# A change to a kernel

A Trainium2 kernel in raw Bass. Each change is traced through the code before it is run; then its result is given, and at the end why.

## The inputs

From the reference program:

~~~python
D_MODEL = 1024
BATCH = 1
SEQ = 512
DEPTH = 1
DN_HEADS = 4
DN_HEAD_DIM = 128
DN_WIDTH = DN_HEADS * DN_HEAD_DIM
CONV_WIDTH = 4
CHUNK = 64
SWA_HEADS = 8
SWA_KV_HEADS = 2
SWA_GROUP = SWA_HEADS // SWA_KV_HEADS
SWA_HEAD_DIM = 64
SWA_WIDTH = SWA_HEADS * SWA_HEAD_DIM
SWA_KV_WIDTH = SWA_KV_HEADS * SWA_HEAD_DIM
WINDOW = 128
MIX_WIDTH = DN_WIDTH + SWA_WIDTH
IN_SIZES = (3 * DN_WIDTH, DN_WIDTH, DN_HEADS, DN_HEADS, SWA_WIDTH, SWA_KV_WIDTH, SWA_KV_WIDTH)
IN_COLS = sum(IN_SIZES)
N_EXPERTS = 32
TOP_K = 4
D_FF = D_MODEL
SWIGLU_ALPHA = 1.702
SWIGLU_LIMIT = 7.0
MOE_BLOCK = 128
EPS = 1e-6
NEG = -1e30
DEPTH_2 = 2
N_MIXERS = 2
N_Q_HEADS = 8
N_KV_HEADS = 2
HEAD_DIM = D_MODEL // N_Q_HEADS
Q_PER_KV = N_Q_HEADS // N_KV_HEADS
ROT_DIM = HEAD_DIM // 4
ROPE_THETA = 500000.0
BLOCK = 128
D_RNN = 3 * D_MODEL // 2
N_RNN_BLOCKS = 16
RNN_BLOCK_W = D_RNN // N_RNN_BLOCKS
CONV_W = 4
CONV_LEFT = 2
LRU_C = 8.0
D_FF_2 = 4 * D_MODEL
DN_ALPHA = (2.0 * DEPTH_2) ** 0.25
def setup_inputs(seed=0):
    out = dict(first_inputs(seed))
    for name, value in second_inputs(seed + 1).items():
        if name != "x":
            out[name + "_2"] = value
    return out
def setup_inputs(seed=0):
    import zlib
    import numpy as np
    out = dict(_drawn_inputs(seed))
    spreads = {}
    factors = {'norm1_w': 4.923,
     'dn_norm_w': 6.085,
     'q_norm_w': 8.0,
     'k_norm_w': 8.0,
     'sinks': 102.767,
     'norm2_w': 3.078,
     'b_router': 3.99,
     'b_up': 8.0,
     'b_down': 48.4,
     'attn_sinks_2': 64.0,
     'rnn_conv_b_2': 3.176,
     'rnn_b_a_2': 59.2,
     'rnn_b_x_2': 23.728}
    for name, (base, spread) in spreads.items():
        noise = np.random.default_rng([zlib.crc32(name.encode()), seed]).standard_normal(out[name].shape)
        drawn = base * np.exp(spread * noise) if base else spread * noise
        out[name] = jnp.asarray(drawn.astype(out[name].dtype))
    for name, factor in factors.items():
        out[name] = (out[name] * factor).astype(out[name].dtype)
    return out
~~~

## The kernel

This version passes the check below. Parts that the changes do not touch are left out, as marked.

~~~python
from contextlib import ExitStack
import numpy as np
import concourse.bass as bass
from concourse import mybir
ALU = mybir.AluOpType
ACT = mybir.ActivationFunctionType
AX_X = mybir.AxisListType.X
F32 = mybir.dt.float32
BF16 = mybir.dt.bfloat16
I32 = mybir.dt.int32
U32 = mybir.dt.uint32
P = 128
T = 512
TT = T // P
D = 1024
KT = D // P
CH = 512
DH, DD = 4, 128
C = 64
NC = T // C
NS = DH * NC
SH, SG, SD = 8, 2, 64
SQ = SH // SG
E, TOPK = 32, 4
UNIT = 32
UNITS = (6, 5) + (4,) * 3 + (3,) * 9 + (2,) * 13 + (1,) * 4 + (0,)
QUADS = tuple((u + 1) // 2 for u in UNITS)
QBASE = tuple(sum(QUADS[:r]) for r in range(E))
NQ = sum(QUADS)
RANKS = (14, 15, 0, 27, 28, 16, 1, 29, 17, 2, 30, 3, 18, 4, 19, 5, 20, 6, 21, 7, 22, 8, 23, 9, 24, 10, 25, 11, 12, 26, 13)
BLK = 2 * UNIT
MAXO = 64
LROWS = E * T + P
DUMMY = 2 * T * TOPK * 2
FAR = 65536.0
ALPHA, LIMIT = 1.702, 7.0
EPS, NEG = 1e-6, -1e30
QH, KH, HD = 8, 2, 128
QK = QH // KH
ROT = HD // 4
RW, RB = 96, 16
LRU_C = 8.0
LN_EPS = 1e-5
DN_ALPHA = 4.0 ** 0.25
def constants():
    k = {}
    k["ident"] = np.eye(P, dtype=np.float32)
    r = np.arange(P)
    same = (r[:, None] // C) == (r[None, :] // C)
    k["upper"] = (same & (r[:, None] <= r[None, :])).astype(np.float32)
    k["upstrict"] = (r[:, None] < r[None, :]).astype(np.float32)
    k["lowstrict"] = (same & (r[:, None] > r[None, :])).astype(np.float32)
    low = same & (r[:, None] > r[None, :])
# ... lines 54 to 60 stand in the diff
    valid = (rel >= 0) & (rel < P)
    tab = np.where(valid[:, None, :], -slopes[None, :, None] * rel[:, None, :], NEG).astype(np.float32)
    k["swbias"] = np.ascontiguousarray(tab.reshape(P, SH * 2 * P))
    m = np.zeros((P, TT, 3 * P), np.float32)
    kj = np.arange(3 * P)[None, :]
    for b in range(TT):
        kpos = b * P - P + kj
        ok = (np.abs(r[:, None] + P - kj) <= P) & (kpos >= 0) & (kpos < T)
        m[:, b] = np.where(ok, 0.0, NEG)
    k["gqbias"] = m.reshape(P, TT * 3 * P)
    inv = 500000.0 ** (-np.arange(0, ROT, 2, dtype=np.float32) / ROT)
    ang = (np.arange(T, dtype=np.float32)[:, None] * inv[None, :].astype(np.float32)).astype(np.float32)
    cs = np.stack([np.cos(ang), np.sin(ang)], 0).astype(np.float32)
    k["rope"] = np.ascontiguousarray(cs.reshape(2, TT, P, ROT // 2).transpose(2, 1, 0, 3)).reshape(P, -1)
    k["iota32"] = np.broadcast_to(np.arange(E, dtype=np.float32), (P, E)).copy()
    tok = np.arange(TT)[None, :, None] * P + r[:, None, None]
    pairs = np.stack([np.broadcast_to(tok, (P, TT, TOPK)), tok * TOPK + np.arange(TOPK)[None, None, :]], -1)
    y = 2 * pairs[..., 1:]
    k["pairs"] = np.ascontiguousarray(np.concatenate([pairs[..., 0:1], y, y + 1], -1).astype(np.int32).reshape(P, -1))
    k["pmod"] = (r % E).astype(np.float32)[:, None].copy()
    row = np.zeros(256, np.float32)
    row[0:NQ + 1] = 2 * UNIT * np.arange(NQ + 1)
    row[64:128] = np.arange(64)
    row[128:160] = 2 * UNIT * np.array(QBASE)
    row[160:192] = UNIT * np.array(UNITS)
    rc = np.tile(row, (P, 1))
    rc[:, 240] = (r // UNIT) % 2 - 2
    k["route"] = rc
    k["pairsf"] = np.ascontiguousarray((pairs + np.array([0, 1])).astype(np.float32).reshape(P, 16, 2).transpose(0, 2, 1).reshape(P, 32))
    return k
def build(nc, A, out, dbg=None):
    ctx = ExitStack()
    sems = {}
    def S(name):
        if name not in sems:
            sems[name] = ctx.enter_context(nc.semaphore(name))
        return sems[name]
    with ctx:
        ctx.enter_context(nc.allow_non_contiguous_dma(reason="small vectors laid along the partitions"))
        def sb(name, shape, dt=F32):
# ... lines 101 to 107 left out
        stage = sb("stage", [P, D])
# ... lines 109 to 112 left out
        ident = sb("ident", [P, P])
# ... lines 114 to 116 left out
        ones = sb("ones", [P, P])
        small = sb("small", [P, 256])
# ... lines 119 to 124 left out
        ps = ctx.enter_context(nc.psum_tensor("ps", [P, 8, CH], F32))
        scratch = slots[:, 2:6].rearrange("p s k n -> p (s k n)")
        scratch0 = slots[:, 0:4].rearrange("p s k n -> p (s k n)")
# ... lines 128 to 134 left out
        def load(sp, s, src, dst=None):
# ... lines 136 to 160 left out
        def sp_constants(sp, first):
# ... lines 162 to 167 left out
            for name, t in (("ident", ident), ("upper", upper), ("upstrict", upstrict), ("lowstrict", lowstrict)):
# ... lines 169 to 191 left out
        def ada_first_pe(pe):
# ... lines 193 to 200 left out
            for j in range(4):
                ins = pe.matmul(ps[:, j], ones[0:1, :], ada_b0[:, j * CH:(j + 1) * CH], start=False, stop=True)
# ... lines 203 to 211 left out
        def ada_pool(g):
            g.memset(epsc[:, 0:1], EPS * DD)
            g.memset(epsc[:, 1:2], EPS)
# ... lines 215 to 217 left out
            g.memset(ones[:], 1.0).then_inc(S("ones_ready"), 1)
        def norm1_dve(v):
# ... lines 220 to 227 left out
            for t in range(TT):
                dst = (stage, tmp)[t % 2]
# ... lines 230 to 269 left out
        def ada_c_act(a):
            a.activation(cT[:, 1], cT[:, 1], ACT.Silu)
            a.drain()
            a.copy(ada_pick, ident[0:8, 0:8].unsqueeze(2).broadcast_to([8, 8, 32]))
# ... lines 274 to 302 left out
        def mod_load(sp, key, scale_at, shift_at, gate_at, norm=None):
# ... lines 304 to 307 left out
        def rms_scales_dve(v, key):
            for t in range(TT):
                v.tensor_tensor_reduce(stage[:], X[:, t], X[:, t], 1.0, 0.0, ALU.mult, ALU.add, small[:, t:t + 1])
                v.drain()
            v.tensor_scalar(small[:, 4:8], small[:, 0:4], 1.0 / D, EPS, ALU.mult, ALU.add).then_inc(S("var"), 1)
            v.wait_ge(S("sd"), before("sd", key) + 1)
            v.reciprocal(small[:, 0:4], small[:, 8:12])
            v.drain()
        def rms_scales_act(a, key):
            a.wait_ge(S("var"), before("var", key) + 1)
            a.activation(small[:, 8:12], small[:, 4:8], ACT.Sqrt).then_inc(S("sd"), 1)
        def norm_dve(v, key):
# ... lines 320 to 324 left out
            with v.Fori(0, TT) as t:
                v.wait_ge(S("stage_free"), t + 1 + before("stage_free", key))
                v.wait_ge(S("h2_tile"), t + 1)
                v.scalar_tensor_tensor(stage[:], X[:, t], small[:, bass.ds(t, 1)], modA[:], ALU.mult, ALU.mult)
                v.drain()
                v.tensor_tensor(stage[:], stage[:], modB[:], ALU.add).then_inc(S("stage_ready"), 1)
        def turn_pe(pe, key, staged=1):
            pe.nop().then_inc(S("stage_free"), 1)
            with pe.Fori(0, TT // staged) as i:
                for j in range(staged):
                    t = i * staged + j
                    src = (stage, tmp)[j]
                    pe.wait_ge(S("stage_ready"), t + 1 + before("stage_ready", key))
                    pe.wait_ge(S("turned_out"), t + 1 + before("turned_out", key))
                    for k in range(KT):
                        ins = pe.transpose(ps[:, 6 + k // 4, (k % 4) * P:(k % 4 + 1) * P], src[:, k * P:(k + 1) * P], ident[:])
# ... lines 341 to 350 left out
        wab = sb("wab", [P, KT, 2 * DH])
# ... lines 352 to 378 left out
                    else:
                        pe.wait_ge(S("z_read" if i == 4 else "sw_read"), t + 1)
                    for k in range(KT):
                        ins = pe.matmul(ps[:, t, 0:cols], hT[:, k, t * P:(t + 1) * P], slots[:, s, k, 0:cols], start=k == 0, stop=k == KT - 1)
                    ins.then_inc(S("product"), 1)
                pe.drain().then_inc(freed[s], 1)
            pe.wait_ge(S("proj_in"), 80)
            for u in range(TT):
                for k in range(KT):
                    ins = pe.matmul(ps[:, 4, u * 8:(u + 1) * 8], hT[:, k, u * P:(u + 1) * P], wab[:, k], start=k == 0, stop=k == KT - 1)
            ins.then_inc(S("product_ab"), 1)
        def proj_dve(v):
            v.wait_ge(S("proj_in"), 80)
            v.nop().then_inc(S("bank_free"), 4)
            for j in range(12):
                u, y = ps[:, j % 4], stage[:, (j % 2) * CH:(j % 2 + 1) * CH]
                v.wait_ge(S("product"), before("product", "q") + j + 1)
                if j >= 2:
                    v.wait_ge(S("conv_silu"), j - 1)
                v.tensor_scalar(y, u, convw[:, j, 3:4], None, ALU.mult)
                for w in (2, 1, 0):
                    v.drain()
                    ins = v.scalar_tensor_tensor(y[:, 3 - w:], u[:, 0:T - 3 + w], convw[:, j, w:w + 1], y[:, 3 - w:], ALU.mult, ALU.add)
                ins.then_inc(S("conv_ready"), 1)
                v.drain().then_inc(S("bank_free"), 1)
            for t in range(TT):
                v.wait_ge(S("product"), before("product", "q") + 16 + t + 1)
                v.tensor_copy(swtok[:, t, 0:CH], ps[:, t]).then_inc(S("sw_read"), 1)
            for t in range(TT):
                v.wait_ge(S("product"), before("product", "q") + 20 + t + 1)
                v.tensor_copy(swtok[:, t, CH:768], ps[:, t, 0:256])
        def proj_act(a):
            for j in range(12):
                a.wait_ge(S("conv_ready"), j + 1)
                a.activation(qkvT[:, j], stage[:, (j % 2) * CH:(j % 2 + 1) * CH], ACT.Silu).then_inc(S("conv_silu"), 1)
            for t in range(TT):
                a.wait_ge(S("product"), before("product", "q") + 12 + t + 1)
                a.activation(mixed[:, t, 0:CH], ps[:, t], ACT.Silu).then_inc(S("z_read"), 1)
        def pairs4(at):
            return scratch0[:, at:at + 2048].rearrange("p (h u n) -> p h u n", h=DH, u=TT)
# ... lines 419 to 424 stand in the diff
        vn = [flatH[:, CH * j:CH * (j + 1)].rearrange("p (h d) -> p h d", h=DH) for j in (2, 3)]
        st = [flatH[:, CH * j:CH * (j + 1)].rearrange("p (h d) -> p h d", h=DH) for j in (4, 5)]
        sdec = flatH[:, CH * 6:CH * 7].rearrange("p (h d) -> p h d", h=DH)
        er = [stage[:, CH * j:CH * (j + 1)] for j in range(2)]
        consts16 = sb("consts16", [P, 16])
        g_s = sb("g_s", [P, 80])
        cdec = sb("cdec", [P, NS])
        a_pre, a_abs, b_pre, beta, g_ = (g_s[:, 16 * j:16 * (j + 1)] for j in range(5))
# ... lines 433 to 439 stand in the diff
            return ap.rearrange("p (h u) -> p h u", h=DH)
        def bc(ap, n):
            return ap.unsqueeze(2).broadcast_to([P, ap.shape[1], n])
        def rows4(m):
            return dmask[:, m].unsqueeze(1).broadcast_to([P, TT, P])
        def bank4(b):
            return ps[:, b].rearrange("p (u n) -> p u n", u=TT)
        def half(n):
            return slice(C * (n % 2), C * (n % 2) + C)
# ... lines 449 to 455 stand in the diff
                    pe.wait_ge(S("sys_made"), 2 * h - 2)
                for u in range(TT):
                    kt = qkvT[:, 4 + h, u * P:(u + 1) * P]
                    pe.matmul(ps[:, 2 + h % 2, u * P:(u + 1) * P], kt, kt, start=True, stop=True)
                    ins = pe.matmul(ps[:, 6 - h % 2, u * P:(u + 1) * P], kt, qkvT[:, h, u * P:(u + 1) * P], start=True, stop=True)
                ins.then_inc(S("kk_ps"), 1)
            def sums(h):
                pe.wait_ge(S("gm_ready"), h + 1)
                if h >= 2:
                    pe.wait_ge(S("decay_sum"), h - 1)
                    pe.wait_ge(S("decays"), 2 * h - 3)
                pe.matmul(ps[:, h % 2], ones[:], gm[:, h].rearrange("p u n -> p (u n)"), start=True, stop=True).then_inc(S("gsum_ps"), 1)
            def turn_system(h):
                pe.wait_ge(S("sys_made"), 2 * h + 1)
                if h:
                    pe.wait_ge(S("sysT_out"), h)
                for u in range(TT):
                    pe.matmul(ps[:, 7, u * P:(u + 1) * P], sysA[:, h, u], ident[:], start=True, stop=False)
# ... lines 474 to 489 stand in the diff
                    sums(h + 2)
                turn_system(h)
                if h + 2 < DH:
                    products(h + 2)
            def residual(i):
                if i < 4:
                    pe.wait_ge(S("inv_begun"), i + 1)
                else:
                    pe.wait_ge(S("inv_out"), i - 3)
                if i >= 2:
                    pe.wait_ge(S("q_out"), i - 1)
                for u in range(TT):
                    ins = pe.matmul(ps[:, i % 2, u * P:(u + 1) * P], sysT[:, i % 4, u], inv[:, i % 4, u], start=True, stop=True)
                ins.then_inc(S("q_ps"), 1)
            def correction(i):
                pe.wait_ge(S("q_out"), i + 1)
                if i:
                    pe.wait_ge(S("inv_out"), i)
                for u in range(TT):
                    if i < NSLOT - 4:
                        pe.matmul(ps[:, 2, u * P:(u + 1) * P], invT[:, i % 4, u], qsb[i % 2][:, u], start=True, stop=True)
                    ins = pe.matmul(ps[:, 3, u * P:(u + 1) * P], qsb[i % 2][:, u], invT[:, i % 4, u], start=True, stop=True)
                ins.then_inc(S("inv_ps"), 1)
            def turn_kv(u):
                if u:
                    pe.wait_ge(S("k_out"), u)
                    pe.wait_ge(S("v_out"), u)
                for h in range(DH):
                    pe.transpose(ps[:, 4, h * P:(h + 1) * P], qkvT[:, 4 + h, u * P:(u + 1) * P], ident[:])
                    ins = pe.transpose(ps[:, 5, h * P:(h + 1) * P], qkvT[:, 8 + h, u * P:(u + 1) * P], ident[:])
                ins.then_inc(S("kv_ps"), 1)
            pe.wait_ge(S("sys_made"), 6)
            for n in range(2):
                ada_pe(pe, n)
            for i in range(NSLOT):
                residual(i)
                if i:
                    correction(i - 1)
                else:
                    pe.wait_ge(S("sys_made"), 8)
# ... lines 530 to 534 left out
            for u in range(TT):
                for h in range(DH):
                    ins = pe.matmul(ps[:, 2 + u, h * P:(h + 1) * P], kbt[:, h, u], invT[:, h, u], start=True, stop=True)
                ins.then_inc(S("kv_ps"), 1)
            def from_v(u):
                for h in range(DH):
                    ins = pe.matmul(ps[:, u % 2, h * DD:(h + 1) * DD], invT[:, h, u], vbt[:, h, u], start=h == 0, stop=False)
                return ins
            from_v(0)
            for i in range(NSLOT + 2, NSLOT + 4):
                ada_pe(pe, i)
            pe.wait_ge(S("v_out"), 2 * TT)
            for n in range(NC):
                u, r = n // 2, half(n)
                cols = slice(u * P + C * (n % 2), u * P + C * (n % 2) + C)
                ob = 3 + u % 3
                pe.wait_ge(S("state"), n + 1)
                for h in range(DH):
                    ins = pe.matmul(ps[r, u % 2, h * DD:(h + 1) * DD], wT[:, h, u, C * (n % 2):C * (n % 2) + C], st[n % 2][:, h], start=False, stop=h == DH - 1)
                ins.then_inc(S("ws_ps"), 1)
                if n == 6:
                    pe.wait_ge(S("mixed_out"), 1)
                for h in range(DH):
                    pe.matmul(ps[r, ob, h * DD:(h + 1) * DD], qkvT[:, h, cols], st[n % 2][:, h], start=h == 0, stop=False)
                pe.wait_ge(S("v_new"), n + 1)
                if n < NC - 1:
                    for h in range(DH):
                        ins = pe.matmul(ps[:, 2, h * DD:(h + 1) * DD], kdt[r, h, u], vn[u % 2][r, h], start=True, stop=True)
                    ins.then_inc(S("kv_state"), 1)
                for h in range(DH):
                    ins = pe.matmul(ps[r, ob, h * DD:(h + 1) * DD], attT[r, h, u, C * (n % 2):C * (n % 2) + C], vn[u % 2][r, h], start=False, stop=h == DH - 1)
                if n % 2:
                    ins.then_inc(S("o_ps"), 1)
                elif u + 1 < TT:
                    if u:
                        pe.wait_ge(S("v_new"), n)
                    from_v(u + 1)
                ada_pe(pe, NSLOT + 4 + n)
        def dn_act(a):
            ada_c_act(a)
            for j in (4, 5, 6, 7, 0, 1, 2, 3):
                a.activation(sqs[:, j], qkvT[:, j], ACT.Square).then_inc(S("sq_ready"), 1)
            a.wait_ge(S("dn_scalar_dve"), DN_STEP["ab_ready"])
            a.activation(beta, b_pre, ACT.Sigmoid).then_inc(S("dn_scalar_act"), 1)
            a.activation(a_abs, a_abs, ACT.Exp, scale=-1.0)
# ... lines 580 to 587 stand in the diff
                a.wait_ge(S("decay_sum"), h + 1)
                a.activation(cdec[:, h * NC:(h + 1) * NC], ps[:, h % 2].rearrange("p (n c) -> p n c", c=C)[:, :, C - 1], ACT.Exp)
                if h >= 2:
                    a.wait_ge(S("q_decayed"), h - 1)
                a.activation(er[h % 2], ps[:, h % 2], ACT.Exp).then_inc(S("decays"), 1)
                for u in range(TT):
                    a.activation(sysA[:, h, u], sysA[:, h, u], ACT.Exp, scale=-1.0, bias=gcol[:, h * TT + u:h * TT + u + 1])
                for u in range(TT):
                    ins = a.activation(attT[:, h, u], attT[:, h, u], ACT.Exp, bias=ngcol[:, h * TT + u:h * TT + u + 1])
                ins.then_inc(S("decays"), 1)
            def turned_system(h):
                a.wait_ge(S("sysT_ps"), h + 1)
                a.copy(sysT[:, h], bank4(7)).then_inc(S("sysT_out"), 1)
            exps(0)
# ... lines 602 to 607 stand in the diff
                a.wait_ge(S("dn_scalar_dve"), DN_STEP["scalars"])
                for h in range(DH):
                    ins = a.activation(vbt[:, h, u], ps[:, 5, h * P:(h + 1) * P], ACT.Copy, scale=vb[:, h * TT + u:h * TT + u + 1])
                ins.then_inc(S("v_out"), 1)
            for g in range(5):
                ada_act(a, g)
            for u in range(TT):
                a.wait_ge(S("kv_ps"), TT + u + 1)
                a.copy(wT[:, :, u], ps[:, 2 + u].rearrange("p (h n) -> p h n", h=DH)).then_inc(S("v_out"), 1)
            ada_act(a, 5)
            def squares(u):
                a.wait_ge(S("o_ps"), u + 1)
                a.drain()
                for h in range(DH):
                    ins = a.activation(er[u % 2][:, h * DD:(h + 1) * DD], ps[:, 3 + u % 3, h * DD:(h + 1) * DD], ACT.Square, accum_out=o_ss[:, u * DH + h:u * DH + h + 1])
                ins.then_inc(S("o_sq"), 1)
            def root(u):
                a.wait_ge(S("o_ms"), u + 1)
                a.activation(o_ss[:, u * DH:(u + 1) * DH], o_ss[:, u * DH:(u + 1) * DH], ACT.Sqrt, scale=1.0 / DD, bias=epsc[:, 1:2]).then_inc(S("o_root"), 1)
            for n in range(NC):
                u, r = n // 2, half(n)
                a.wait_ge(S("ws_ps"), n + 1)
                a.copy(vn[u % 2][r], ps[r, u % 2].rearrange("p (h d) -> p h d", h=DH)).then_inc(S("v_new"), 1)
                if n >= 2 and n % 2 == 0:
                    squares(u - 1)
                if n >= 4 and n % 2 == 0:
                    root(u - 2)
                if n == 4:
                    ada_act(a, 6)
            squares(3)
            root(2)
            root(3)
            ada_act(a, 7)
            a.wait_ge(S("ada_out0"), 64 * 4)
            a.wait_ge(S("ada_out1"), 64 * 4)
        def dn_dve(v):
            ab = ps[:, 4, 0:32].rearrange("p (u j) -> p j u", j=8)
            v.wait_ge(S("dn_in"), 48)
            v.wait_ge(S("product_ab"), 1)
            v.tensor_copy(by_pair(b_pre), ab[:, 4:8])
            v.tensor_tensor(by_pair(a_pre), ab[:, 0:4], bc(consts16[:, 4:8], TT), ALU.add)
            v.drain()
# ... lines 650 to 660 stand in the diff
            v.drain()
            v.tensor_tensor(by_pair(g_), by_pair(a_pre), bc(consts16[:, 8:12], TT), ALU.mult).then_inc(S("dn_scalar_dve"), 1)
# ... lines 663 to 678 stand in the diff
                v.wait_ge(S("kk_ps"), h + 1)
                v.wait_ge(S("decays"), 2 * h + 2)
                for u in range(TT):
                    ins = v.scalar_tensor_tensor(sysA[:, h, u], sysA[:, h, u], arow[:, h * TT + u:h * TT + u + 1], ps[:, 2 + h % 2, u * P:(u + 1) * P], ALU.mult, ALU.mult)
                ins.then_inc(S("sys_made"), 1)
                v.tensor_tensor(attT[:, h], attT[:, h], bank4(6 - h % 2), ALU.mult).then_inc(S("sys_made"), 1)
                v.tensor_tensor(qkvT[:, h], qkvT[:, h], er[h % 2], ALU.mult).then_inc(S("q_decayed"), 1)
                v.drain()
                v.tensor_tensor(inv[:, h], sysA[:, h], rows4(2), ALU.mult)
                v.drain()
# ... lines 689 to 695 stand in the diff
            v.drain()
            def corrected(i):
                g = i % 4
                v.wait_ge(S("inv_ps"), i + 1)
                if i < NSLOT - 4:
                    v.tensor_tensor(inv[:, g], inv[:, g], bank4(2), ALU.add)
                v.tensor_tensor(invT[:, g], invT[:, g], bank4(3), ALU.add).then_inc(S("inv_out"), 1)
                v.drain()
            def per(s, u):
                return by_pair(s)[:, :, u:u + 1].broadcast_to([P, DH, P])
            for i in range(NSLOT):
                v.wait_ge(S("q_ps"), i + 1)
                v.tensor_tensor(qsb[i % 2], bank4(i % 2), rows4(4 + i // 4), ALU.mult).then_inc(S("q_out"), 1)
                if i:
                    corrected(i - 1)
                if i < TT:
                    v.wait_ge(S("kv_ps"), i + 1)
                    kp = ps[:, 4].rearrange("p (h n) -> p h n", h=DH)
                    v.tensor_tensor(kbt[:, :, i], kp, per(kw, i), ALU.mult)
                    v.tensor_tensor(kdt[:, :, i], kp, per(ek[:, 16:32], i), ALU.mult).then_inc(S("k_out"), 1)
                elif i < 2 * TT:
                    if i == TT:
                        v.wait_ge(S("dnw_in"), 176)
                    m = mixed[:, i - TT, 0:CH].rearrange("p (h d) -> p h d", h=DH)
                    v.tensor_tensor(m, m, dnw[:].unsqueeze(1).broadcast_to([P, DH, DD]), ALU.mult)
            corrected(NSLOT - 1)
            def o_mean(u):
                v.wait_ge(S("o_sq"), u + 1)
                o = o_ss[:, u * DH:(u + 1) * DH]
                v.tensor_tensor(o, o, by_pair(rqk[:, 0:16])[:, :, u], ALU.mult).then_inc(S("o_ms"), 1)
            def o_out(u):
                v.wait_ge(S("o_root"), u + 1)
                o, sc = o_ss[:, u * DH:(u + 1) * DH], o_sc[:, u * DH:(u + 1) * DH]
                v.reciprocal(sc, o)
                v.drain()
                v.tensor_tensor(sc, sc, by_pair(rroot[:, 0:16])[:, :, u], ALU.mult)
                v.drain()
                for h in range(DH):
                    m = mixed[:, u, h * DD:(h + 1) * DD]
                    ins = v.scalar_tensor_tensor(m, ps[:, 3 + u % 3, h * DD:(h + 1) * DD], sc[:, h:h + 1], m, ALU.mult, ALU.mult)
# ... lines 736 to 739 left out
            for n in range(NC - 1):
                v.wait_ge(S("kv_state"), n + 1)
                kv = ps[:, 2].rearrange("p (h d) -> p h d", h=DH)
                v.tensor_tensor(st[(n + 1) % 2], sdec, kv, ALU.add).then_inc(S("state"), 1)
                v.drain()
                if n < NC - 2:
                    v.tensor_tensor(sdec, st[(n + 1) % 2], cdec[:].rearrange("p (h n) -> p h n", h=DH)[:, :, n + 1].unsqueeze(2).broadcast_to([P, DH, DD]), ALU.mult)
# ... lines 747 to 754 left out
        def mixer_loads(sp):
            sp.dma_start(consts16[:, 0:4], A["a_log"].broadcast_to([P, 4])).then_inc(S("dn_in"), 16)
            sp.dma_start(consts16[:, 4:8], A["dt_bias"].broadcast_to([P, 4])).then_inc(S("dn_in"), 16)
            sp.dma_start(dnw[:], A["dn_norm_w"].broadcast_to([P, DD])).then_inc(S("dnw_in"), 16)
# ... lines 759 to 762 left out
        dnw = sb("dnw", [P, DD])
        qnw = sb("qnw", [P, 2 * SD])
        sinks = sb("sinks", [P, 2 * SH])
        swb = scratch0[:, 0:2048].rearrange("p (h n) -> p h n", h=SH)
        lg = scratch0[:, 2048:4096].rearrange("p (h n) -> p h n", h=SH)
        pT = scratch0[:, 4096:6144].rearrange("p (j n) -> p j n", j=16)
        sqn = scratch0[:, 6144:6784]
        qTc = scratch0[:, 6912:7424].rearrange("p (j n) -> p j n", j=4)
        kTw = scratch0[:, 7424:7680]
        vw = scratch0[:, 7680:7936].rearrange("p (b n) -> p b n", b=2)
        sq = scratch0[:, 7936:8576]
# ... lines 774 to 776 left out
        def sw_dve(v):
# ... lines 778 to 781 left out
            with v.Fori(0, TT) as t:
# ... lines 783 to 787 left out
                v.tensor_scalar(small[:, 0:NH], small[:, 0:NH], 1.0 / SD, EPS, ALU.mult, ALU.add).then_inc(S("sw_ms"), 1)
                v.wait_ge(S("sw_rms"), t + 1)
                v.reciprocal(small[:, 0:NH], small[:, 0:NH])
# ... lines 791 to 823 left out
                v.reciprocal(small[:, 32:40], small[:, 32:40])
# ... lines 825 to 829 left out
        def sw_act(a):
            with a.Fori(0, TT) as t:
                a.wait_ge(S("sw_ms"), t + 1)
                a.activation(small[:, 0:NH], small[:, 0:NH], ACT.Sqrt).then_inc(S("sw_rms"), 1)
# ... lines 834 to 839 left out
        def sw_pe(pe):
            pe.nop().then_inc(S("att_tile_done"), 1)
            with pe.Fori(0, TT) as t:
                pe.wait_ge(S("att_normed"), t + 1)
                for j in range(4):
                    pe.transpose(ps[:, 4, j * P:(j + 1) * P], sqn[:, j * P:(j + 1) * P], ident[:])
                pe.transpose(ps[:, 5, 0:P], sqn[:, 512:640], ident[:]).then_inc(S("att_turned"), 1)
# ... lines 847 to 852 left out
                for j in range(16):
                    h, b = j // 2, j % 2
                    ins = pe.transpose(ps[:, j // 4, (j % 4) * P:(j % 4 + 1) * P], lg[:, h, b * P:(b + 1) * P], ident[:])
# ... lines 856 to 865 left out
        def turn_tiles_dve(v, key, src):
            with v.Fori(0, TT) as t:
                v.wait_ge(S("stage_free"), t + 1 + before("stage_free", key))
                v.tensor_copy(stage[:], src[:, t]).then_inc(S("stage_ready"), 1)
# ... lines 870 to 881 left out
        def pair_dve_residual(v, key):
            v.nop().then_inc(S("bank_free"), TT)
            v.wait_ge(S("mod_in"), before("mod_in", key) + 112)
            for h in range(2):
                for t in range(TT):
                    v.wait_ge(S("product"), before("product", key) + h * TT + t + 1)
                    c = slice(h * CH, (h + 1) * CH)
                    v.tensor_tensor(stage[:, 0:CH], ps[:, t], modG[:, c], ALU.mult).then_inc(S("bank_free"), 1)
                    v.drain()
                    v.tensor_tensor(X[:, t, c], X[:, t, c], stage[:, 0:CH], ALU.add)
# ... lines 892 to 965 left out
        def route_pe(pe):
# ... lines 967 to 972 left out
            for u in range(TT):
                pe.matmul(ps[0:E, 2, 0:1], mask[:, u], ones[:, 0:1], start=u == 0, stop=u == TT - 1)
            for u in range(TT):
                pe.matmul(ps[0:E, 2, E:2 * E], ones[:, 0:E], mask[:, u], start=u == 0, stop=u == TT - 1)
            for t in range(TT):
                for u in range(t + 1):
                    ins = pe.matmul(ps[:, 1, t * E:(t + 1) * E], upstrict[:] if u == t else ones[:], mask[:, u], start=u == 0, stop=u == t)
# ... lines 980 to 982 left out
            pe.matmul(ps[:, 3, E:3 * E], ones[0:E, :], diag, start=True, stop=True)
# ... lines 984 to 990 left out
        def route_blocks_pe(pe):
            pe.wait_ge(S("route_step"), 7)
            pe.matmul(ps[:, 5, 128:128 + MAXO], ones[0:E, :], ov_ge[0:E], start=True, stop=True)
            pe.matmul(ps[0:1, 5, 192:192 + MAXO], ov[0:E, 1:2], ov_ge[0:E], start=True, stop=True)
            pe.matmul(ps[0:1, 5, 256:257], ov[0:E, 1:2], ones[0:E, 0:1], start=True, stop=True).then_inc(S("route_product"), 1)
# ... lines 996 to 1000 left out
        def route_dve(v):
# ... lines 1002 to 1019 left out
            v.tensor_copy(again.rearrange("p (u h n) -> p u h n", u=2, h=2),
                          ident[0:64, 0:64].rearrange("p (u n) -> p u n", u=2).unsqueeze(2).broadcast_to([64, 2, 2, UNIT]))
# ... lines 1022 to 1037 left out
            v.tensor_scalar(diag[:, 0:E], ident[0:E, 0:E], base, None, ALU.mult)
            v.tensor_scalar(diag[:, E:2 * E], ident[0:E, 0:E], cap, None, ALU.mult)
# ... lines 1040 to 1078 left out
            v.tensor_scalar(xempty, ps[0:64, 4, NQ:2 * NQ], 0.0, float(T), ALU.is_equal, ALU.mult)
# ... lines 1080 to 1083 left out
            v.tensor_scalar(yempty, ps[:, 5, 0:NQ], 0.0, float(DUMMY), ALU.is_equal, ALU.mult)
# ... lines 1085 to 1101 left out
            v.scalar_tensor_tensor(place, io32.unsqueeze(1).broadcast_to([P, TT, E]), float(T), place, ALU.mult, ALU.add)
# ... lines 1103 to 1112 left out
            v.reciprocal(small[:, 8:12], small[:, 8:12])
# ... lines 1114 to 1117 left out
            v.tensor_scalar(ov_e, ps[:, 5, 128:128 + MAXO], float(E - 1), None, ALU.min)
# ... lines 1119 to 1125 left out
            v.tensor_scalar(ov_at[0:1], ov_at[0:1], float(BLK), None, ALU.mult)
            v.drain()
            v.scalar_tensor_tensor(ov_at[0:1], ov_e[0:1], float(T), ov_at[0:1], ALU.mult, ALU.add)
            v.drain()
            v.tensor_scalar(tab[:, E + MAXO:E + 2 * MAXO], ov_at[0:1], float(LROWS - BLK), None, ALU.min).then_inc(S("blocks_listed"), 1)
            v.drain()
        ohs = work[:, 7168:7680].rearrange("p (j e) -> p j e", e=E)
        def h2_pool(g, key):
            g.nop().then_inc(S("h2_tile"), 1)
            with g.Fori(0, TT) as t:
                g.wait_ge(S("stage_ready"), t + 1 + before("stage_ready", key))
                g.dma_start(h2_dram[bass.ds(t * P, P), :], stage[:]).then_inc(S("h2_out"), 16)
# ... lines 1138 to 1144 left out
        gbuf, lbuf, sbuf_, ybuf = (t[:].rearrange("p (b n) -> p b n", b=2) for t in (stage, tmp, modA, modB))
# ... lines 1146 to 1198 left out
        def moe_sp(sp):
            sp.wait_ge(S("experts_ranked"), 1)
            for i in range(NPASS + 1):
                if i < NPASS:
                    e = sp.value_load(tab[0:1, RANKS[i]:RANKS[i] + 1], min_val=0, max_val=E - 1)
                    for j, s in enumerate(up_slot[i]):
                        load(sp, s, moe_up_w(e, j), upw[s])
                if i:
                    e = sp.value_load(tab[0:1, RANKS[i - 1]:RANKS[i - 1] + 1], min_val=0, max_val=E - 1)
                    for j, s in enumerate(down_slot[i - 1]):
# ... lines 1209 to 1221 left out
        def moe_gather(g, i):
# ... lines 1223 to 1225 left out
            for q, units, at in quads(i):
                n = units * UNIT
                to = xg[i % 4][q * 64:q * 64 + n] if q < 2 else xg_rest[0:n]
                g.indirect_dma_start(to, None, h2_dram, bass.IndirectOffsetOnAxis(ap=xsl[0:n, at:at + 1], axis=0),
# ... lines 1230 to 1237 left out
        def block_gather(g):
            settle(g)
            g.indirect_dma_start(xg[3][0:BLK], None, h2_dram, bass.IndirectOffsetOnAxis(ap=idxA[:, 0:1], axis=0)).then_inc(S("block_x"), 16)
        def moe_pool(g):
# ... lines 1242 to 1250 left out
            for j in range(TT * TOPK):
                g.indirect_dma_start(list_dram, bass.IndirectOffsetOnAxis(ap=sloti[:, j:j + 1], axis=0),
# ... lines 1253 to 1256 left out
            for i in range(NPASS):
                if i + 4 < NPASS:
                    moe_gather(g, i + 4)
                for q, units, at in quads(i):
# ... lines 1261 to 1263 left out
                    g.indirect_dma_start(y2_dram, bass.IndirectOffsetOnAxis(ap=ysl[0:n, at:at + 1], axis=0), ybuf[0:n, d % 2], None,
# ... lines 1265 to 1272 left out
            with g.Fori(0, nb) as b:
                g.wait_ge(S("y_ready"), b + (UPS + 1))
                settle(g)
                g.indirect_dma_start(y2_dram, bass.IndirectOffsetOnAxis(ap=idxB[:], axis=0), ybuf[:, UPS % 2], None,
# ... lines 1277 to 1286 left out
        def moe_pe(pe):
            came = [0] * 4
            def turn_x(i):
# ... lines 1290 to 1292 left out
                for tile, r0, n, ks in x_runs(i):
                    for j in range(KT // ks):
                        if m >= 2:
                            pe.wait_ge(S("moe_turned_out"), m - 1)
                        for k in range(ks):
                            ins = pe.transpose(ps[:, 6 + m % 2, k * n:(k + 1) * n], tile[0:n, (ks * j + k) * P:(ks * j + k + 1) * P], ident[0:n, 0:n])
# ... lines 1299 to 1301 left out
            def up(i):
# ... lines 1303 to 1307 left out
                for k in range(KT + 1):
# ... lines 1309 to 1313 left out
                    for q, two, at in quads(i):
                        tiles = [(side, u, h) for side in range(2) for u in range(two) for h in range(2)]
                        for n, (side, u, h) in enumerate(tiles):
# ... lines 1317 to 1327 left out
            def turn_act(i):
                for q, two, at in quads(i):
# ... lines 1330 to 1332 left out
                    for j in range(4):
                        ins = pe.transpose(ps[:, 6 + m % 2, j * P:j * P + n], acts[0:n, (up_piece[i] + q) % 3, j * P:(j + 1) * P], ident[0:n, 0:n])
                    ins.then_inc(S("moe_turned"), 1)
            def down(i):
# ... lines 1337 to 1344 left out
                for k in range(KT + 1):
                    if k == 4 and UNITS[rank] % 2 == 0:
                        take(pe, sl[1])
                    for q, two, at in quads(i):
                        bank = down_banks[i][q]
                        h, j = k // 4, k % 4
                        if two == 2:
                            for n, (u, half) in enumerate(((0, 0), (0, 1), (1, 0), (1, 1))):
# ... lines 1353 to 1358 left out
                        elif k < 3 or k == KT:
# ... lines 1360 to 1364 left out
                            for n, (h, half) in enumerate(((0, 0), (0, 1), (1, 0), (1, 1))):
# ... lines 1366 to 1391 left out
            with pe.Fori(0, nb) as b:
                pe.wait_ge(S("block_x"), b * 16 + 16)
                pe.wait_ge(S("moe_turned_out"), b * 2 + PIECES)
                for k in range(KT):
                    ins = pe.matmul(ps[:, 6, k * BLK:(k + 1) * BLK], xg[3][0:BLK, k * P:(k + 1) * P], ident[0:BLK, 0:BLK], start=True, stop=True)
# ... lines 1397 to 1400 left out
                for k in range(KT):
                    if k % 2 == 0:
                        pe.wait_ge(landed[k // 2], b * 16 + (16 * uses[k // 2] + 16))
                    for side in range(2):
                        for n, (u, h) in enumerate(tiles4):
# ... lines 1406 to 1410 left out
                for side in range(2):
                    for n, (u, h) in enumerate(tiles4):
# ... lines 1413 to 1415 left out
                for j in range(4):
                    ins = pe.transpose(ps[:, 7, j * P:(j + 1) * P], acts[:, 0, j * P:(j + 1) * P], ident[:])
                ins.then_inc(S("moe_turned"), 1)
                pe.wait_ge(S("moe_turned_out"), b * 2 + (PIECES + 2))
                for k in range(KT):
                    if k % 4 == 0:
                        pe.wait_ge(landed[4 + k // 4], b * 16 + (16 * uses[4 + k // 4] + 16))
                    for n, (u, half) in enumerate(tiles4):
# ... lines 1424 to 1427 left out
                for n, (u, half) in enumerate(tiles4):
# ... lines 1429 to 1520 left out
        def piece_pe(pe, key, t, src, bank):
# ... lines 1522 to 1527 left out
            for k in range(KT):
                ins = pe.transpose(ps[:, b + k // 4, (k % 4) * P:(k % 4 + 1) * P], src[:, k * P:(k + 1) * P], ident[:])
# ... lines 1530 to 1553 left out
        def comb_dve(v):
            for t in range(TT):
# ... lines 1556 to 1560 left out
                v.tensor_scalar(stage[:], yt[:, 0], gates[:, 4 * t:4 * t + 1], None, ALU.mult)
                for j in range(1, TOPK):
                    v.drain()
                    ins = v.scalar_tensor_tensor(stage[:], yt[:, j], gates[:, 4 * t + j:4 * t + j + 1], stage[:], ALU.mult, ALU.add)
# ... lines 1565 to 1567 left out
                v.tensor_tensor(stage[:], stage[:], modG[:], ALU.mult)
                v.drain()
                v.tensor_tensor(X[:, t], X[:, t], stage[:], ALU.add).then_inc(S("stage_ready"), 1)
# ... lines 1571 to 1581 left out
        def ln_tile_dve(v, key, t, sem, count, added=None):
# ... lines 1583 to 1597 left out
            v.reciprocal(rs[:, t:t + 1], sd_[:, t:t + 1])
# ... lines 1599 to 1621 left out
        def ln_stats_act(a, key, t):
            a.wait_ge(S("ln_sum"), LN[key] + t + 1)
            a.activation(stage[:], X[:, t], ACT.Identity, scale=-1.0 / D, accum_out=nm[:, t:t + 1])
            a.drain()
            a.activation(stage[:], X[:, t], ACT.Square, bias=nm[:, t:t + 1], accum_out=va[:, t:t + 1])
            a.drain()
            a.activation(sd_[:, t:t + 1], va[:, t:t + 1], ACT.Sqrt, scale=1.0 / D, bias=epsc[:, 2:3]).then_inc(S("ln_squares"), 1)
# ... lines 1629 to 1652 left out
        def at_pe(pe):
# ... lines 1654 to 1669 left out
            for g in range(KH):
                for t in range(TT):
                    ins = pe.transpose(ps[:, 4 + g, t * P:(t + 1) * P], qtok[:, t, QH * HD + g * HD:QH * HD + (g + 1) * HD], ident[:])
            ins.then_inc(S("k_turned"), 1)
            with pe.Fori(0, TT) as t:
                pe.wait_ge(S("att_normed"), t + (TT + 1))
                for h in range(QH):
                    ins = pe.transpose(ps[:, 6 + h // 4, (h % 4) * P:(h % 4 + 1) * P], stage[:, h * HD:(h + 1) * HD], ident[:])
# ... lines 1678 to 1685 left out
                for g in range(KH):
                    pe.wait_ge(S("att_exp"), t * 2 + (g + 1 + TT))
                    for j in range(12):
                        ins = pe.transpose(ps[:, 4 + j // 4, (j % 4) * P:(j % 4 + 1) * P], glogs[g][:, j // 3, (j % 3) * P:(j % 3 + 1) * P], ident[:])
# ... lines 1690 to 1698 left out
        def at_dve(v):
# ... lines 1700 to 1724 left out
            with v.Fori(0, TT) as t:
                v.tensor_copy(stage[:], qtok[:, t, 0:D]).then_inc(S("att_normed"), 1)
# ... lines 1727 to 1741 left out
                for g in range(KH):
# ... lines 1743 to 1746 left out
                    v.reciprocal(sm, sm)
# ... lines 1748 to 1860 left out
        def mlp_act(a, key):
            a.nop().then_inc(S("hid_free"), 4)
            with a.Fori(0, NB) as b:
                for j in range(8):
                    a.wait_ge(S("hid"), b * 8 + (j + 1) + before("hid", key))
                    a.wait_ge(S("relu_free"), b * 8 + (j + 1) + before("relu_free", key))
                    a.activation(stage[:, (j % 2) * CH:(j % 2 + 1) * CH], ps[:, j % 4], ACT.Relu).then_inc(S("hid_free"), 1)
        def mlp_dve(v, key):
            def squares(b):
                for j in range(8):
                    r = stage[:, (j % 2) * CH:(j % 2 + 1) * CH]
# ... lines 1872 to 1890 left out
        uu, aa = stage[0:RW, 0:CH], stage[0:RW, CH:2 * CH]
# ... lines 1892 to 1914 left out
        def rnn_w_out(sp, h, s0, reach=None):
# ... lines 1916 to 1920 left out
        def rnn_gate_loads(sp, d):
            if d:
                sp.wait_ge(S("wg_free"), 1)
            for j, name in enumerate(("rnn_w_a_2", "rnn_w_x_2")):
# ... lines 1925 to 1959 left out
        gst = stage[0:RW].rearrange("p (b n) -> p b n", b=2)
# ... lines 1961 to 1974 left out
        decays = [four(flat[0][:, 0:2048]), four(flat[1][:, 0:2048]), four(flat[5][:, 0:2048])]
        inputs = [four(flat[0][:, 2048:4096]), four(flat[1][:, 2048:4096]), four(flat[5][:, 2048:4096])]
        mults = [four(flat[3][:, 0:2048]), four(flat[3][:, 2048:4096]), four(work[:, 11264:13312])]
        squares = [stage[0:RW, 0:CH], stage[0:RW, CH:2 * CH], tmp[0:RW, 0:CH], tmp[0:RW, CH:2 * CH]]
# ... lines 1979 to 1990 left out
        def rnn2_act(a):
# ... lines 1992 to 2014 left out
            for k in range(NBAT + 1):
                if k < NBAT:
                    front(k)
                if k:
                    a.wait_ge(S("one_m"), k)
                    a.activation(mults[(k - 1) % 3], mults[(k - 1) % 3], ACT.Sqrt).then_inc(S("mult_ready"), 1)
# ... lines 2021 to 2072 left out
        gin = stage[0:RW].rearrange("p (b n) -> p b n", b=2)
# ... lines 2074 to 2259 left out
_OUTS = [((1, 512, 1024), 'float32')]
def kernel(**inputs):
# ... lines 2262 to 2274 left out
    for i, (shape, dtype) in enumerate(_OUTS):
# ... lines 2276 to 2280 left out
~~~

## The check

Each version is built for the chip and then run in the instruction-level simulator with its race detector on. The run must end, and the outputs must be finite and agree with the reference within bounds. A version can fail by a data race, a semaphore race, a deadlock, NaN or inf, wrong values, a read of memory that it has not written, or a refusal by the build. The simulator fills memory that was never written with NaN and refuses most reads of bytes that still belong to an earlier tile. The race detector takes semaphore waits and drains, with what follows from them, as order. Queue order serves between TensorE's matmuls and transposes, except in the row-tile case below; on another engine it does not order a compute instruction's write after an earlier compute instruction's read, whatever the distance. It also counts as data races, when nothing orders them, two engines on one PSUM bank and 32-partition quadrant, reads included; two matmuls from different row tiles of one tiling mode into one bank and quadrant; and two Pool instructions in which different Q7 cores both read or both write the same 16 partitions, the cores being counted from each operand's start partition. A wait on an engine's compute instruction covers its earlier compute instructions. Most reads of SBUF or PSUM bytes last written under another tensor's name are refused, padding included.

## Change 1, to the kernel above

~~~diff
--- before.py
+++ after.py
@@ -54,7 +54,8 @@
     def band(b):
         return ((r[:, None] // (2 * b)) == (r[None, :] // (2 * b))) & (r[:, None] // b % 2 == 1) & (r[None, :] // b % 2 == 0)
     k["dnmask"] = np.concatenate([np.where(low, 0.0, -NEG), np.where(same & ~low, 0.0, NEG), band(1), np.eye(P) + band(1).T]
-                                 + [band(2 << i) for i in range(5)], axis=1).astype(np.float32)
+                                 + [band(2 << i) for i in range(5)]
+                                 + [np.broadcast_to(np.arange(15)[None, :] == 7, (P, 15))], axis=1).astype(np.float32)
     kj = np.arange(2 * P)[None, :]
     rel = (r[:, None] + P - kj).astype(np.float32)
     slopes = 2.0 ** (-8.0 * np.arange(1, SH + 1, dtype=np.float32) / SH)
@@ -419,6 +420,8 @@
         gm, sysA, attT, sysT, inv, invT, vbt = (pairs4(2048 * j) for j in range(7))
         kbt, kdt, wT = gm, sysA, sysT
         dmask = scratch0[:, 14336:14336 + 9 * P].rearrange("p (m n) -> p m n", m=9)
+        one_at = scratch0[:, 14336 + 9 * P:14336 + 9 * P + 15]
+        sqrow = stage[0:8, CH:2 * CH]
         flatH = hT[:].rearrange("p k t -> p (k t)")
         sqs = flatH.rearrange("p (j t) -> p j t", j=8)
         qsb = [flatH[:, CH * j:CH * (j + 1)].rearrange("p (u n) -> p u n", u=TT) for j in range(2)]
@@ -433,7 +436,7 @@
         rqk, rroot, ek = (small[:, 64 + 32 * j:96 + 32 * j] for j in range(3))
         gcol, ngcol, arow, kw, vb = (small[:, 160 + 16 * j:176 + 16 * j] for j in range(5))
         o_ss, o_sc = small[:, 0:16], small[:, 16:32]
-        DN_STEP = {"beta_ready": 1, "sp_ln": 2, "root_ready": 3, "ek_ready": 4, "ab_ready": 1, "rr_ready": 2, "g_ready": 3, "gcol_out": 4, "scalars": 5, "sq_sum": 1, "gcum_ps": 2}
+        DN_STEP = {"beta_ready": 1, "sp_ln": 2, "ek_ready": 3, "root_ready": 4, "ab_ready": 1, "g_ready": 2, "gcol_out": 3, "sq_row": 4, "rr_ready": 5, "scalars": 6, "gcum_ps": 1, "sq_sum": 2, "sq_turned": 3}
         NLEV = 5
         NSLOT = 4 * NLEV
         def by_pair(ap):
@@ -449,7 +452,7 @@
         def dn_moves(sp):
             sp.memset(edge[:, 0:1], NEG)
             sp.memset(edge[:, 1:TT], 0.0)
-            sp.dma_start(scratch0[:, 14336:14336 + 9 * P], A["k_dnmask"]).then_inc(S("dn_in"), 16)
+            sp.dma_start(scratch0[:, 14336:14336 + 9 * P + 15], A["k_dnmask"]).then_inc(S("dn_in"), 16)
         def dn_pe(pe):
             def products(h):
                 if h >= 2:
@@ -474,16 +477,20 @@
                     ins = pe.matmul(ps[:, 7, u * P:(u + 1) * P], ident[:], ident[:], start=False, stop=True)
                 ins.then_inc(S("sysT_ps"), 1)
             products(0)
-            for j in (4, 5, 6, 7, 0, 1, 2, 3):
-                pe.wait_ge(S("sq_ready"), (j + 4) % 8 + 1)
-                for u in range(TT):
-                    ins = pe.matmul(ps[:, 7, 4 * j + u:4 * j + u + 1], sqs[:, j, u * P:(u + 1) * P], ones[:, 0:1], start=True, stop=True)
-            ins.then_inc(S("dn_scalar_pe"), 1)
-            products(1)
             pe.wait_ge(S("dn_scalar_dve"), DN_STEP["g_ready"])
             pe.matmul(ps[:, 4, 64:80], upper[:], g_, start=True, stop=True)
             pe.matmul(ps[:, 4, 80:96], lowstrict[:], g_, start=True, stop=True).then_inc(S("dn_scalar_pe"), 1)
+            pe.wait_ge(S("dn_in"), 48)
+            for n, j in enumerate((4, 5, 6, 7, 0, 1, 2, 3)):
+                pe.wait_ge(S("sq_ready"), n + 1)
+                ins = pe.matmul(ps[0:8, 7], one_at[:, 7 - j:15 - j], sqs[:, j], start=n == 0, stop=n == 7)
+            ins.then_inc(S("dn_scalar_pe"), 1)
+            products(1)
             sums(0)
+            pe.wait_ge(S("dn_scalar_dve"), DN_STEP["sq_row"])
+            for u in range(TT):
+                ins = pe.matmul(ps[:, 7, u * 8:(u + 1) * 8], sqrow[:, u * P:(u + 1) * P], ident[0:8, 0:8], start=True, stop=True)
+            ins.then_inc(S("dn_scalar_pe"), 1)
             sums(1)
             for h in range(DH):
                 if h + 2 < DH:
@@ -580,8 +587,6 @@
             a.activation(consts16[:, 8:12], consts16[:, 0:4], ACT.Exp)
             a.drain()
             a.activation(a_abs, a_abs, ACT.Ln, bias=1.0).then_inc(S("dn_scalar_act"), 1)
-            a.wait_ge(S("dn_scalar_dve"), DN_STEP["rr_ready"])
-            a.activation(rroot, rqk, ACT.Sqrt).then_inc(S("dn_scalar_act"), 1)
             a.wait_ge(S("dn_scalar_dve"), DN_STEP["gcol_out"])
             a.activation(ek, ps[:, 4, 64:96], ACT.Exp).then_inc(S("dn_scalar_act"), 1)
             def exps(h):
@@ -602,6 +607,9 @@
             for h in range(DH):
                 if h + 1 < DH:
                     exps(h + 1)
+                if h == DH - 2:
+                    a.wait_ge(S("dn_scalar_dve"), DN_STEP["rr_ready"])
+                    a.activation(rroot, rqk, ACT.Sqrt).then_inc(S("dn_scalar_act"), 1)
                 turned_system(h)
             for u in range(TT):
                 a.wait_ge(S("kv_ps"), u + 1)
@@ -650,11 +658,6 @@
             v.tensor_scalar(a_abs, a_pre, -1.0, None, ALU.mult)
             v.drain()
             v.tensor_tensor(a_abs, a_abs, a_pre, ALU.max).then_inc(S("dn_scalar_dve"), 1)
-            v.wait_ge(S("dn_scalar_pe"), DN_STEP["sq_sum"])
-            v.tensor_scalar(rqk[:, 0:16], ps[:, 7, 0:16], EPS, float(DD), ALU.add, ALU.mult)
-            v.tensor_scalar(rqk[:, 16:32], ps[:, 7, 16:32], EPS, None, ALU.add)
-            v.drain()
-            v.reciprocal(rqk, rqk).then_inc(S("dn_scalar_dve"), 1)
             v.wait_ge(S("dn_scalar_act"), DN_STEP["sp_ln"])
             v.scalar_tensor_tensor(a_pre, a_pre, 0.0, a_abs, ALU.max, ALU.add)
             v.tensor_scalar(consts16[:, 8:12], consts16[:, 8:12], -1.0, None, ALU.mult)
@@ -663,16 +666,27 @@
             v.drain()
             for h in range(DH):
                 v.tensor_tensor(gm[:, h], bc(g_[:, h * TT:(h + 1) * TT], P), upper[:].unsqueeze(1).broadcast_to([P, TT, P]), ALU.mult).then_inc(S("gm_ready"), 1)
-            v.wait_ge(S("dn_scalar_act"), DN_STEP["beta_ready"])
-            v.scalar_tensor_tensor(arow, beta, -1.0, rqk[:, 16:32], ALU.mult, ALU.mult)
             v.wait_ge(S("dn_scalar_pe"), DN_STEP["gcum_ps"])
             v.tensor_copy(gcol, ps[:, 4, 64:80])
             v.tensor_scalar(ngcol, ps[:, 4, 64:80], -1.0, None, ALU.mult).then_inc(S("dn_scalar_dve"), 1)
+            v.wait_ge(S("dn_scalar_pe"), DN_STEP["sq_sum"])
+            v.tensor_copy(sqrow, ps[0:8, 7]).then_inc(S("dn_scalar_dve"), 1)
+            def lengths():
+                v.wait_ge(S("dn_scalar_pe"), DN_STEP["sq_turned"])
+                lens = ps[:, 7, 0:32].rearrange("p (u j) -> p j u", j=8)
+                v.tensor_scalar(by_pair(rqk[:, 0:16]), lens[:, 0:4], EPS, float(DD), ALU.add, ALU.mult)
+                v.tensor_scalar(by_pair(rqk[:, 16:32]), lens[:, 4:8], EPS, None, ALU.add)
+                v.drain()
+                v.reciprocal(rqk, rqk).then_inc(S("dn_scalar_dve"), 1)
+                v.drain()
+                v.scalar_tensor_tensor(arow, beta, -1.0, rqk[:, 16:32], ALU.mult, ALU.mult)
             def sums(h):
                 v.wait_ge(S("gsum_ps"), h + 1)
                 v.tensor_tensor(sysA[:, h], bank4(h % 2), rows4(0), ALU.add)
                 v.tensor_tensor(attT[:, h], bank4(h % 2), rows4(1), ALU.add).then_inc(S("decay_sum"), 1)
             sums(0)
+            v.wait_ge(S("dn_scalar_act"), DN_STEP["ek_ready"])
+            lengths()
             for h in range(DH):
                 if h + 1 < DH:
                     sums(h + 1)
@@ -689,7 +703,6 @@
                 v.tensor_tensor(inv[:, h], inv[:, h], ident[:].unsqueeze(1).broadcast_to([P, TT, P]), ALU.add)
                 v.wait_ge(S("sysT_out"), h + 1)
                 v.tensor_tensor(invT[:, h], sysT[:, h], rows4(3), ALU.mult).then_inc(S("inv_begun"), 1)
-            v.wait_ge(S("dn_scalar_act"), DN_STEP["ek_ready"])
             v.wait_ge(S("dn_scalar_act"), DN_STEP["root_ready"])
             v.tensor_tensor(kw, arow, ek[:, 0:16], ALU.mult)
             v.tensor_tensor(vb, beta, rroot[:, 16:32], ALU.mult).then_inc(S("dn_scalar_dve"), 1)
~~~

### Trace

1. The hunks, in the diff's order.
   - `constants`: 15 columns are appended to `dnmask`, column 7 being one.
   - Views: `one_at` is the 15 columns after `dmask`; `sqrow = stage[0:8, CH:2*CH]`.
   - `DN_STEP` is renumbered.
   - `dn_moves`: the DMA is widened by 15 columns.
   - `dn_pe`: `g_ready` and the bank 4 sums come first. The square sums become eight accumulating matmuls into `ps[0:8, 7]`. `products(1)` moves, and four small turning matmuls write `ps[:, 7, 0:32]`.
   - `dn_act`: the root moves from before `ek` to the `h == 2` trip.
   - `dn_dve`: the `rqk` block and `arow` move into `lengths()`, after `sums(0)`. A copy to `sqrow` is new, and the `ek_ready` wait moves.

2. Constants and space. The original pieces number 4 + 5 = 9 blocks of 128, so `dnmask` is 1152 + 15 = 1167 wide. The destination is 14336 to 15503. `scratch0` covers four slots of 8 * 512 = 4096, or 16384 columns, so it fits. The seventh `pairs4` ends at 14336. The declaration of the DRAM constants is left out; no printed line fixes the old width.

3. Who writes `one_at` before PE reads it? The widened DMA raises `dn_in` by 16, and the two `consts16` loads give 32. PE waits for 48, the full total, so all three have landed. That closes it.

4. Arithmetic of the selector. `one_at[:, 7 - j:15 - j]` has eight columns, and its one sits at local index 7 - (7 - j) = j. For j=4 the slice is 3:11, row 4; for j=0 it is 7:15, row 0; for j=3 it is 4:12, row 3. Each matmul is K=128, M=8, N=512, one bank. `start` is on n=0 only, so later trips add, with zeros in the other rows. The Trainium skill's page "PSUM — Partial Sum Buffer" says the first matmul clears the bits of the bank and written quadrant; no other write to bank 7 falls inside the group. The sums are right.

5. Turning back. `sqrow[:, u*P:(u+1)*P]` is [8,128] and `ident[0:8,0:8]` is [8,8], giving [128,8] at columns 8u. `lens` reads these as (j, u): j=0..3 are queries, scaled by `DD`, and j=4..7 are keys. `by_pair` addresses 4h+u, matching the old column 4j+u. The four matmuls share row tile 0 and write separate columns.

6. Counters. DVE increments run: `a_abs` 1, `g_` 2, `ngcol` 3, `sqrow` 4, reciprocal 5, `vb` 6. PE: `lowstrict` 1, squares 2, turning 3. ACT: beta 1, Ln 2, ek 3, root 4. All agree with `DN_STEP`, and each is raised by one engine in one order.

7. Can the new order deadlock? ACT's squares and `sp_ln` need only `ab_ready` from DVE, which yields `g_ready` = 2. PE gives 1, DVE gives 3, PE finishes the squares and gives 2, and DVE copies and gives 4. PE's `sums(0)` needs `gm_ready` 1, already given. DVE then does its `sums(0)`, and PE passes 4 and gives 3. `ek` needs only 3 from DVE. `lengths` runs. ACT's root at h=2 needs 5, long given. No cycle.

8. Bank 7. The DVE copy follows `sq_sum`, PE overwrites after `sq_row`, DVE reads after `sq_turned`, and `turn_system(0)` waits for `sys_made` 1, raised after `lengths`. ACT reads bank 4 only after `gcol_out`, when DVE has read it. `products(1)` uses banks 3 and 5. No collision appears.

9. `sqrow` shares bytes with `er[1]`. Earlier ACT reads of `stage` precede the `Square` instructions whose counts PE awaited. ACT writes `er[1]` in `exps(1)`, which needs `decay_sum` 2 from DVE's `sums(1)`. That comes after `lengths` waited for `sq_turned`, so PE has finished reading. Closed by `DN_STEP["sq_turned"]`.

10. Within `lengths`: the two `rqk` writes, a drain, the reciprocal, a drain, then `arow`. `beta` is covered by `ek_ready` = 3, which lies past ACT's first increment. `rroot` is read after `root_ready` = 4.

11. What orders the new `arow` write before its first read? The write is `v.scalar_tensor_tensor(arow, beta, -1.0, rqk[:, 16:32], ...)`, with neither increment nor drain. For h=0 the following DVE instructions are `sums(1)`: a wait for `gsum_ps` 2 and two `tensor_tensor`. Then come waits for `kk_ps` 1 and `decays` 2, and the multiply taking `arow[:, 0:1]` as its scalar. The first drain stands after the `q_decayed` instruction, past this read.

12. Do those waits carry the order through another engine? `gsum_ps` 2 follows PE's wait for `sq_row` = 4, before `arow`. `kk_ps` 1 comes from `products(0)`, earlier still. `decays` 2 is the end of `exps(0)`, whose wait is `decay_sum` 1, raised by `sums(0)`, also before `arow`. The increment `decay_sum` 2 does follow `arow`, but it leads to `decays` 3 and 4, awaited only at h=1. `rr_ready` precedes `arow` as well. No path exists.

13. Did the old placement have one? `arow` stood before the `ngcol` instruction that raised `gcol_out`. ACT awaited that before `ek` and `exps(0)`, and DVE awaited `decays` 2, so the chain covered `arow`. The move past `sums(0)` breaks it.

14. Does queue order serve instead? The Trainium skill's page "VectorE: DVE Perf Modes" says the pipeline drain does not make a same-engine read after write safe, and that one intervening operation removed the stale read as measured. So the chip may well give right values behind two 512-wide operations. The check takes waits and drains as order and grants queue order to TensorE. Its wording on other engines speaks of write after read, leaving some doubt for this direction. For h=1 onward the h=0 drain covers `arow`, and `kw` is covered too.

15. Weighing: arithmetic, counters, bank 7 and `sqrow` hold. The one open place is `arow` at h=0, unordered on every schedule since both accesses lie on VectorE with neither drain nor returning semaphore between. The forecast is a data race reported there. A pass would require the detector to accept the intervening VectorE work as order.

Verdict before the run: it fails with a data race (chance of passing: 33 in 100).

### Result

The version failed with a data race.

~~~text
RaceCondition: Single-core race (core 0)
READ(small) without proper synchronization with prior op WRITE(small) which is DVE instruction #95, but this READ is only synchronized with DVE instructions through #94.
Prior Instruction I-11277 : DVE TensorScalarPtr out=[dt.float32@small_set+192:[[256, 128], [1, 16]]] in=[dt.float32@g_s_set+48:[[80, 128], [1, 16]], -1, dt.float32@small_set+80:[[256, 128], [1, 16]]] op0=AluOpType.mult reverse0=False op1=AluOpType.mult reverse1=False apply_transpose=False is_tensor_scalar_addr=False is_scalar_tensor_tensor=True is_tensor_tensor_scan=False negate_second_output=False 
Current Instruction I-11283 : DVE TensorScalarPtr wait:S[decays]>=2 out=[dt.float32@slots_set+2048:[[24576, 128], [1, 128]]] in=[dt.float32@slots_set+2048:[[24576, 128], [1, 128]], dt.float32@small_set+192:[[256, 128], [1, 1]], dt.float32@ps_set+1024:[[4096, 128], [1, 128]]] op0=AluOpType.mult reverse0=False op1=AluOpType.mult reverse1=False apply_transpose=False is_tensor_scalar_addr=False is_scalar_tensor_tensor=True is_tensor_tensor_scan=False negate_second_output=False 
~~~

## Trying a fix

Steps 11 to 13 found this: DVE #95 writes `arow` at `small_set+192` (160 + 32), and the h=0 `sysA` multiply reads it, synchronized only through #94 despite `decays` >= 2. The repair needs completion before that multiply; a drain ending `lengths()` covers every head.

~~~diff
--- before.py
+++ after.py
@@ -681,4 +681,5 @@
                 v.drain()
                 v.scalar_tensor_tensor(arow, beta, -1.0, rqk[:, 16:32], ALU.mult, ALU.mult)
+                v.drain()
             def sums(h):
                 v.wait_ge(S("gsum_ps"), h + 1)
~~~

The check takes a drain as order, so every later VectorE read of `arow`, by the `sysA` multiplies and by `kw`, follows its write. The drain adds no count, bytes or wait on another engine, so it can close no cycle. The remaining risk is a second fault behind the first: the widened `dn_moves` DMA and the bytes after `dmask` rest partly on left-out lines. Steps 4 to 9 found nothing else open, so a pass is likely. Chance of passing: 90 in 100.

The patched version passed the check.

The run confirms that `v.drain()` at the end of `lengths()` is enough and that the check reports no second fault; the patched version was not run on a chip. It cures the race with real order and keeps the whole change. A drain between `sums(1)` and the first `sysA` multiply would also supply the order.

## Why change 1 failed

The deciding rule comes from the check and the message: a read after a write on VectorE needs a drain, or a wait whose chain of increments starts at the write or at a later compute instruction of VectorE. Before the change the increments `gcol_out` and `decay_sum` 1, both raised after the `arow` write, carried that order through `decays` 2; now both come before it. On the chip (not run), the Trainium skill's page "VectorE: DVE Perf Modes" reports stale scalar reads between consecutive operations and that one operation between them removed the stale read as measured; two additions stand between here, so probably only the checker objects. The page adds that AWS's compiler treats a same-engine read after write as needing a semaphore.

The trace in hindsight. The forecast of a data race was right, and steps 11 to 13 decided it; they hold.

Step 14's doubt is settled for the check: intervening VectorE work does not count as order for a read after a write. The chip side stays open. Step 2 left the DRAM declaration of `k_dnmask` to unseen lines; the patched version passed with the widened load, so it fits. The selector, `sqrow` and bank 7 findings also stand in the patched version.

To carry over. When a write on an engine other than TensorE moves past the increment that used to cover it, trace each wait between it and its first reader on that engine back to see whether the chain still starts at the write or at a later compute instruction of that engine, and look for a drain between the two.
